# A change to a kernel

A Trainium2 kernel in raw Bass. Each change is traced through the code before it is run; then its result is given, and at the end why.

## The inputs

From the reference program:

~~~python
D_MODEL = 1024
BATCH = 1
SEQ = 256
DEPTH = 2
GRID_W = 64
CTX_LEN = 256
EPS = 1e-6
ROPE_THETA = 10000.0
F32 = jnp.float32
A_HEADS = 4
A_QK_DIM = 64
A_V_DIM = 2 * A_QK_DIM
A_WIDTH = A_HEADS * A_V_DIM
A_PROJ = 2 * (A_HEADS * 2 * A_QK_DIM) + A_WIDTH
Q_BLOCK = 128
B_HEADS = 8
B_HEAD = 64
B_WIDTH = B_HEADS * B_HEAD
B_DECAY_LORA = 64
B_AAA_LORA = 64
B_GATE_LORA = 128
B_GN_EPS = 64e-5
B_PROJ = 3 * B_WIDTH + B_DECAY_LORA + B_AAA_LORA + B_GATE_LORA
C_HEADS = 8
C_HEAD = 64
C_WIDTH = C_HEADS * C_HEAD
C_GROUPS = 2
C_REP = C_HEADS // C_GROUPS
C_STATE = 128
C_CONV = 5
C_CHUNK = 128
C_CONV_DIM = C_WIDTH + 2 * C_GROUPS * C_STATE
C_PROJ = C_WIDTH + C_CONV_DIM + 2 * C_HEADS
D_HEADS = 4
D_KEY = 64
D_VAL = 128
D_WIDTH = D_HEADS * D_VAL
D_GATE_LORA = 16
D_GATE_TAU = 16.0
D_CHUNK = 64
D_PROJ = 2 * D_HEADS * D_KEY + 2 * D_WIDTH + D_GATE_LORA
MLP_HIDDEN = 4 * D_MODEL
EVEN_IN = A_PROJ + B_PROJ
ODD_IN = C_PROJ + D_PROJ
MIX_WIDTH = A_WIDTH + B_WIDTH
def setup_inputs(seed=0):
    out = dict(first_inputs(seed))
    for name, value in second_inputs(seed + 1).items():
        if name != "x":
            out[name + "_2"] = value
    return out
def setup_inputs(seed=0):
    import zlib
    import numpy as np
    out = dict(_drawn_inputs(seed))
    spreads = {}
    factors = {'l0_norm1': 3.296,
     'l0_lam_q1': 4.634,
     'l0_lam_q2': 64.0,
     'l0_lam_k2': 4.171,
     'l0_subln': 10.654,
     'l0_w2_f': 8.0,
     'l0_w2_b': 8.0,
     'l0_a0': 8.0,
     'l0_k_k': 10.434,
     'l0_k_a': 3.922,
     'l0_lnx_w': 7.284,
     'l0_lnx_b': 43.844,
     'l1_conv_b': 6.772,
     'l1_d_skip': 200.0,
     'l1_ssm_norm': 28.752,
     'l1_gk_b_f': 8.0,
     'l1_gk_b_b': 8.0,
     'l1_gla_norm': 43.996,
     'sink_2': 8.0,
     'l0_norm2': 3.631,
     'l1_norm2': 5.185,
     'l1_dt_bias_f': 26.616,
     'l1_dt_bias_b': 29.624,
     'l1_a_log_b': 26.816,
     'l1_a_log_f': 8.0}
    for name, (base, spread) in spreads.items():
        noise = np.random.default_rng([zlib.crc32(name.encode()), seed]).standard_normal(out[name].shape)
        drawn = base * np.exp(spread * noise) if base else spread * noise
        out[name] = __import__('jax').numpy.asarray(drawn.astype(out[name].dtype))
    for name, factor in factors.items():
        out[name] = (out[name] * factor).astype(out[name].dtype)
    return out
~~~

## The kernel

This version passes the check below. Parts that the changes do not touch are left out, as marked.

~~~python
from contextlib import ExitStack
import numpy as np
import concourse.bass as bass
from concourse import mybir
F32 = mybir.dt.float32
F32R = mybir.dt.float32r
I32 = mybir.dt.int32
ALU = mybir.AluOpType
ACT = mybir.ActivationFunctionType
LOG_EXP = "natural_log_exp_and_others"
AX_X = mybir.AxisListType.X
P = 128
D = 1024
KT = D // P
LAT = 256
TOK = 512
# ... lines 17 to 19 left out
FF = 2816
SLOTS = 4
SW = 256
EPS = 1e-6
# ... lines 24 to 26 left out
C_IDENT, C_ONES, C_BLK, C_LE, C_GE = (P * n for n in range(5))
# ... lines 28 to 135 left out
class Stage:
    def __init__(self, net, name):
        self.net, self.nc, self.name, self.sems = net, net.nc, name, []
    def sem(self, what):
        s = self.nc.alloc_semaphore(f"{self.name}_{what}")
        self.sems.append(s)
# ... lines 142 to 147 left out
        return self
    def __exit__(self, *failed):
# ... lines 150 to 157 stand in the diff
class Chain:
    def __init__(self, engine, sem):
        self.engine, self.sem, self.n = engine, sem, 0
# ... lines 161 to 168 left out
    def until(self, n):
        self.engine.wait_ge(self.sem, n)
class Weights:
    def __init__(self, loops, tail, slot, kts=(KT,) * SLOTS, depth=1):
        self.loops, self.tail, self.slot, self.kts, self.depth = loops, tail, slot, kts, depth
        self.total, self.at = SLOTS * loops + tail, 0
# ... lines 175 to 177 left out
    def place(self, q):
# ... lines 179 to 181 left out
    def first(self):
# ... lines 183 to 200 left out
class Net:
    def __init__(self, nc, ctx, ins, out):
# ... lines 203 to 212 left out
        self.PT = sb("PT", [P, 32, TOK])
        self.OT = sb("OT", [P, KT, TOK])
# ... lines 215 to 232 left out
        self.HR, self.OR = (self.rounded(name, [P, KT, TOK]) for name in ("HT", "OT"))
        self.PR = self.rounded("PT", [P, 32, TOK])
        self.RINGR = self.rounded("RING", [P, SLOTS, KT * SW])
        self.XR = self.rounded("XT", [P, KT, TOK])
        self.SCR = self.rounded("SC", [P, 4 * KT * SW])
        self.ps = [ctx.enter_context(nc.psum_tensor(f"bank{b}", [P, 512], F32)) for b in range(8)]
# ... lines 239 to 243 left out
    def const(self, at, width=P):
        return self.CONST[:, at:at + width]
    def eps(self, value):
        at = C_EPS + EPSILONS.index(value)
        return self.CONST[:, at:at + 1]
# ... lines 249 to 277 left out
class Operand:
    def __init__(self, high, low, whole=None):
        self.high, self.low, self.whole = high, low, whole
    def tiles(self):
        return self.whole.shape[1]
# ... lines 283 to 291 left out
class Modulation:
    FIRST, HOSTED, ALL = 8, 16, 48
    def __init__(self, net, ctx):
        self.net, self.nc = net, net.nc
        self.summed, self.copied, self.folded = (ctx.enter_context(net.nc.semaphore(f"mod_{what}"))
                                                 for what in ("summed", "copied", "folded"))
        self.views = [net.ins[f"l{n}_mod_w"].rearrange("(t k) (n m) -> n k t m", k=P, m=SW) for n in range(2)]
        self.c = self.window(0)
        self.rows = net.SC[:, 8700:8956]
        self.sums = net.ps[7][:, 0:SW]
        self.columns = net.ps[7][:, 256:512].rearrange("p (t n) -> p t n", n=2)
        self.batch_columns = net.ps[7][:, 256:512].rearrange("p (b m n) -> p b m n", m=2, n=32)
        self.batches, self.done = [], 0
        self.base = list(net.ring_base)
# ... lines 306 to 311 left out
        s, half = n % SLOTS, self.ALL // 2
# ... lines 313 to 326 left out
    def add(self, pe, n):
        b, s = self.batch(n), n % SLOTS
        slots = self.batches[b]
        if n == slots[0] and b:
            self.fold(pe, b - 1)
        pe.wait_ge(self.net.ring_loaded[s], 16 * (n // SLOTS + 1) + self.base[s])
        for i in range(2):
            for j in range(4):
                kt, group = 4 * i + j, slice(32 * j, 32 * j + 32)
                last = self.nc.tensor.matmul(self.sums[group, :], self.window(n - slots[0])[:, kt, :],
                                             self.net.RING[:, s, SW * kt:SW * kt + SW], start=(n == slots[0] and i == 0),
                                             stop=(n == slots[-1] and i == 1))
        last.then_inc(self.summed, 1)
    def copy(self, act, b):
# ... lines 341 to 343 left out
        act.activation(self.rows, self.sums, ACT.Copy).then_inc(self.copied, 1)
# ... lines 345 to 351 left out
    def biases(self, dve):
        half = self.ALL // 2
        dve.wait_ge(self.folded, self.count(len(self.batches) - 1))
        for slots in self.batches:
            b = self.batch(slots[0])
            for some in (range(slots[0], min(slots[-1] + 1, half)), range(max(slots[0], half), slots[-1] + 1)):
                if some:
                    of = 2 * (some[0] - slots[0])
                    sums = self.batch_columns[:, b, :, of:of + 2 * len(some)].rearrange("p m (i j) -> p m i j", j=2)
                    into = self.net.MOD[:, 2 * some[0]:2 * some[-1] + 2, :].rearrange("p (i m) j -> p m i j", m=2)
                    at = COL[f"l{some[0] // half}_mod_b"] + 2 * (some[0] % half)
                    bias = self.net.PAR[:, at:at + 2 * len(some)].rearrange("p (i m) -> p m i", m=2)
                    for m in range(2):
                        last = self.nc.vector.tensor_tensor(into[:, m], sums[:, m],
                                                            bias[:, m].unsqueeze(2).to_broadcast([P, len(some), 2]), ALU.add)
        return last
    def bias(self, dve, first, last):
        dve.wait_ge(self.folded, last + 1)
        count, layer = 2 * (last + 1 - first), 2 * first // 48
        at = COL[f"l{layer}_mod_b"] + 2 * first - 48 * layer
        return self.nc.vector.tensor_tensor(self.net.MOD[:, 2 * first:2 * last + 2, :], self.columns[:, 0:count, :],
                                            self.net.PAR[:, at:at + count].unsqueeze(2).to_broadcast([P, count, 2]),
                                            ALU.add)
    def gain(self, layer, half):
        net, gain, at = self.net, COL[f"l{layer}_norm{half + 1}"], 48 * layer + 24 * half + 8
        return self.nc.vector.scalar_tensor_tensor(net.AFF[:, 2 * layer + half], net.MOD[:, at:at + 8, :], 1.0,
                                                   net.PAR[:, gain:gain + 8].unsqueeze(2).to_broadcast([P, KT, 2]),
                                                   ALU.add, ALU.mult)
class Part:
    def __init__(self, net, st, name, w, x, before=None, parted=False, banks=8):
        self.net, self.w, self.x, self.before, self.parted, self.banks = net, w, x, before, parted, banks
        self.first_bank = (before.first_bank + before.tiles) % banks if before else 0
        self.high_ready, self.split_ready, self.used, self.taken = (
            st.sem(f"{name}_{what}") for what in ("high_ready", "split_ready", "used", "taken"))
        self.total = w.total
        self.tiles = 2 * self.total // w.depth
        self.base = list(net.ring_base)
        net.spent(w)
    def tile(self, q, m):
        return 2 * (q // self.w.depth) + m
    def bank(self, q, m, tokens=None):
        tile = self.tile(q, m)
        apart = self.parted and tile >= self.tiles - 2 and tokens == Lead.TOKENS[1]
        return self.net.ps[4 + m if apart else (self.first_bank + tile) % self.banks]
    def released(self, tile):
        if not self.parted:
            return tile + 1
        return 2 * tile + 2 if tile < self.tiles - 2 else self.tiles + tile + 1
    def fetch_all(self, sp, following):
        feed(self.net, sp, self.w, lambda q: (self.used, 2 * q + 2), following)
    def high(self, act, q, m):
        net, s, count = self.net, self.w.place(q), self.w.kts[q % SLOTS]
# ... lines 404 to 407 left out
        elif self.before:
            act.wait_ge(self.before.used, 2 * self.before.w.last_in(s) + m + 1)
        act.activation(net.high4(s, m)[:, 0:count, :], net.ring_half(net.RING, s, m, count),
                       ACT.Copy).then_inc(self.high_ready, 1)
    def low(self, dve, q, m):
        net, s, count = self.net, self.w.place(q), self.w.kts[q % SLOTS]
        whole, low = (net.ring_half(ring, s, m, count) for ring in (net.RING, net.RINGR))
        dve.wait_ge(self.high_ready, 2 * q + m + 1)
        net.nc.vector.tensor_tensor(low, whole, net.high4(s, m)[:, 0:count, :].bitcast(F32),
                                    ALU.subtract).then_inc(self.split_ready, 1)
    def ready(self, pe, q, m):
        tile = self.tile(q, m)
        pe.wait_ge(self.split_ready, 2 * q + m + 1)
        if q % self.w.depth == 0:
            if tile >= self.banks:
                pe.wait_ge(self.taken, self.released(tile - self.banks))
            elif self.before:
                pe.wait_ge(self.before.taken, self.before.released(self.before.tiles - self.before.banks + tile))
    def passes(self, q, m, kt, tokens, start=None, stop=None):
        net, s, depth, bank = self.net, self.w.place(q), self.w.depth, self.bank(q, m, tokens)
        turn = q % SLOTS
        at = sum(self.w.kts[turn - turn % depth:turn]) + kt
# ... lines 430 to 436 left out
    def half(self, pe, q, m, tokens, wait=None):
# ... lines 438 to 443 left out
class Lead:
    TOKENS = (slice(0, LAT), slice(LAT, TOK))
    def __init__(self, net, st, layer, half):
        self.net, self.layer, self.half = net, layer, half
        name = f"lead{layer}{half}"
        self.lat_done, self.squared, self.summed, self.rstd_ready, self.scaled, self.high_ready, self.split_ready = (
            st.sem(f"{name}_{what}") for what in ("lat_done", "squared", "summed", "rstd_ready", "scaled",
                                                  "high_ready", "split_ready"))
        self.pool_own, self.act_own = st.sem(f"{name}_pool_own"), st.sem(f"{name}_act_own")
        self.sums, self.square = net.LORA[:, 0, :], net.LORA[:, 1, :]
        self.rstd, self.total = net.SC[:, 8192:8704], net.ps[6]
    def squares(self, pool, part):
        link = Chain(pool, self.pool_own)
        order = [(t, j) for t in range(KT - 2) for j in range(2)] + [(KT - 2, 0), (KT - 1, 0), (KT - 2, 1), (KT - 1, 1)]
        for n, (t, j) in enumerate(order):
            tokens = self.TOKENS[j]
            x, square, sums = self.net.XT[:, t, tokens], self.square[:, tokens], self.sums[:, tokens]
# ... lines 461 to 474 left out
    def roots_and_highs(self, act, between=None):
        net, link = self.net, Chain(act, self.act_own)
        for j, tokens in enumerate(self.TOKENS):
# ... lines 478 to 480 left out
            for t in range(KT):
                act.wait_ge(self.scaled, KT * j + t + 1)
                act.activation(net.OR[:, t, tokens], net.HT[:, t, tokens], ACT.Identity,
                               bias=self.shift(t, j)).then_inc(self.high_ready, 1)
# ... lines 485 to 488 left out
    def scale(self, dve, t, j):
        net, tokens = self.net, self.TOKENS[j]
        net.nc.vector.scalar_tensor_tensor(net.HT[:, t, tokens], net.XT[:, t, tokens],
                                           net.AFF[:, 2 * self.layer + self.half, t, j:j + 1], self.rstd[:, tokens],
                                           ALU.mult, ALU.mult).then_inc(self.scaled, 1)
    def low(self, dve, t, j):
        net, tokens = self.net, self.TOKENS[j]
        dve.wait_ge(self.high_ready, KT * j + t + 1)
        net.nc.vector.scalar_tensor_tensor(net.HR[:, t, tokens], net.HT[:, t, tokens], self.shift(t, j),
                                           net.OR[:, t, tokens].bitcast(F32), ALU.add,
                                           ALU.subtract).then_inc(self.split_ready, 1)
# ... lines 500 to 508 left out
def first_mlp_stage(net, w_out, w_ups, w_downs, w_in, in_order, in_widths):
    nc = net.nc
    HT, PT, OT = net.HT[:, :, :], net.PT[:, :, :], net.OT[:, :, :]
    HR, PR, OR = net.HR[:, :, :], net.PR[:, :, :], net.OR[:, :, :]
    normed = Operand(OR, HR)
    hidden = Operand(PR[:, 0:16, :], PR[:, 16:32, :], PT[:, 16:32, :])
    everything = slice(0, TOK)
    lats, rest = Lead.TOKENS
    with Stage(net, "first_mlp") as st:
        mixed = Part(net, st, "out0", w_out, Operand(HR, OR, OT), parted=True)
        up0 = Part(net, st, "up0_0", w_ups[0], normed, mixed)
        down0 = Part(net, st, "down0_0", w_downs[0], hidden, up0)
        up1 = Part(net, st, "up0_1", w_ups[1], normed, down0)
        down1 = Part(net, st, "down0_1", w_downs[1], hidden, up1, parted=True)
# ... lines 523 to 708 left out
class OddInputs:
    def __init__(self, net, st, odd):
        self.net, self.odd, self.ssd, self.gla = net, odd, SsdMemory(net), GlaMemory(net)
# ... lines 712 to 721 left out
        self.down = net.G2[0:48, :]
# ... lines 723 to 725 left out
        self.bias = lambda d, t: net.par("l1_gk_b_f" if d == 0 else "l1_gk_b_b", t)
        whole = [net.PT[:, 30, :], net.PT[:, 31, :], net.SC[:, 8192:8704], net.SC[:, 8704:9216]]
        self.sums = ([v.rearrange("p (s m) -> p s m", m=LAT) for v in whole] +
                     [net.PT[:, t:t + n, LAT:TOK] for t, n in ((20, 2), (22, 2), (10, 1), (11, 1))])
# ... lines 730 to 732 left out
        net, nc, ssd = self.net, self.net.nc, self.ssd
# ... lines 734 to 774 left out
        self.chain(act.activation(gate, gate, ACT.Exp, scale=-1.0))
        act.activation(gate, gate, ACT.Ln, bias=1.0).then_inc(self.log_ready, 1)
    def on_act(self, act, q):
        net, ssd = self.net, self.ssd
# ... lines 779 to 802 left out
        net, width = self.net, self.ssd.widths[t]
        slot, half = (2, t - 6) if t >= 6 else (4 + t // 2, t % 2)
# ... lines 805 to 833 left out
    def on_dve(self, dve, link, q):
        net, ssd = self.net, self.ssd
# ... lines 836 to 868 left out
        elif q == 7:
            self.convolve(dve, link, 3)
            self.sum_logs(dve, link, 0)
        elif q == 8:
# ... lines 873 to 877 left out
            self.lows(dve, link, 1)
        elif q == 9:
# ... lines 880 to 895 stand in the diff
        of = self.y or self.x
        for t in range(KT - 2):
            pool.wait_ge(part.taken, t + 1)
            if t == 0:
                link(pool.tensor_tensor(self.sums, of[t], of[t], ALU.mult))
                continue
            link(pool.tensor_tensor(self.scratch, of[t], of[t], ALU.mult))
            step = pool.tensor_tensor(self.sums, self.sums, self.scratch, ALU.add)
            if t < KT - 3:
# ... lines 905 to 914 stand in the diff
        nc.tensor.matmul(total, ones, self.last_squares[0], start=False, stop=False)
        pe.wait_ge(self.last_square, 2)
# ... lines 917 to 927 stand in the diff
        dve.wait_ge(self.root_ready, 1)
        def scale(t):
            into = y[t] if y else x[t]
            step = vector.scalar_tensor_tensor(into, into, self.y_gains[t], self.r1, ALU.mult, ALU.mult)
            return link.later(step) if y else step.then_inc(self.renewed, 1)
        def low(t):
            dve.wait_ge(self.high_ready, t + 1)
# ... lines 935 to 947 stand in the diff
                between[t]()
        if self.gains:
            low(KT - 1)
    def highs(self, act, between={}):
        for t in range(KT):
            act.wait_ge(self.renewed, t + 1)
            act.activation(self.net.OR[:, t, 0:LAT], self.x[t], ACT.Copy, scale=self.gains[t]).then_inc(self.high_ready, 1)
            act.activation(self.squares[t], self.x[t], ACT.Square).then_inc(self.x_squared, 1)
            if t in between:
                between[t]()
    def add_second_squares(self, pool, link):
        pool.wait_ge(self.split_ready, KT)
        for t in range(1, KT):
            pool.wait_ge(self.x_squared, t + 1)
            step = pool.tensor_tensor(self.sums_2, self.squares[0] if t == 1 else self.sums_2, self.squares[t], ALU.add)
            if t < KT - 1:
                link(step)
            else:
# ... lines 966 to 972 stand in the diff
        self.net = net
        (self.rows_in, self.turned, self.copied, self.squared, self.summed_up, self.summed, self.root_ready) = (
            st.sem(f"memory_{what}") for what in ("rows_in", "turned", "copied", "squared", "summed_up", "summed",
                                                  "root_ready"))
        self.rows = net.XT[:, :, LAT:TOK]
        self.raw, self.sums = net.HT[:, :, LAT:TOK], net.G2[:, LAT:2 * LAT]
# ... lines 979 to 996 left out
    def square(self, act, f):
# ... lines 998 to 1000 left out
        act.activation(self.rows[:, f, :], self.raw[:, f, :], ACT.Square).then_inc(self.squared, 1)
# ... lines 1002 to 1018 left out
        act.activation(into, into, ACT.Exp, scale=-0.5).then_inc(self.root_ready, 1)
class RecallSplit:
    def __init__(self, net, st, layer):
        self.net, self.mem = net, SecondMemory(net)
        self.gains = [net.par("g_mem_2", KT * layer + t) for t in range(KT)]
        self.high_ready, self.split_ready = st.sem(f"memory{layer}_high_ready"), st.sem(f"memory{layer}_split_ready")
    def high(self, act, t):
        act.activation(self.net.XR[:, t, LAT:TOK], self.mem.memory[:, t, :], ACT.Copy,
                       scale=self.gains[t]).then_inc(self.high_ready, 1)
    def low(self, dve, t):
        dve.wait_ge(self.high_ready, t + 1)
        self.net.nc.vector.scalar_tensor_tensor(self.net.OR[:, t, LAT:TOK], self.mem.memory[:, t, :], self.gains[t],
# ... lines 1031 to 1038 stand in the diff
    def products(self, pe, renewal, recall_split):
        lats = slice(0, LAT)
        self.x = self.of_memory
        for q in range(2):
            for m in range(2):
                if q == 0 and m == 0:
                    self.ready(pe, q, m)
                    for kt in range(KT):
                        pe.wait_ge(recall_split.split_ready, 1 + kt)
                        step = self.passes(q, m, kt, lats)
                        if kt == 4:
                            renewal.sum_first(pe)
                    step.then_inc(self.used, 1)
                else:
                    self.half(pe, q, m, lats)
        self.x = self.of_x
        rows_side_by_side(pe, self, 2, renewal.split_ready, slots=1)
        for q in range(3, 7):
            for m in range(2):
                self.half(pe, q, m, lats)
                if q == 4 and m == 0:
                    renewal.sum_second(pe)
    def take(self, dve, q, m, renewal):
        net = self.net
        dve.wait_ge(self.used, 2 * q + m + 1)
        if q == 2 and m == 0:
            dve.wait_ge(renewal.root_ready, 2)
        net.nc.vector.tensor_tensor(net.PT[:, self.at(q, m), 0:LAT], self.bank(q, m)[:, 0:LAT],
                                    SecondMemory(net).memory_root if q < 2 else renewal.r2,
                                    ALU.mult).then_inc(self.taken, 1)
def rows_side_by_side(pe, part, q, split_ready, order=range(KT), slots=2):
    for n, kt in enumerate(order):
        pe.wait_ge(split_ready, n + 1)
# ... lines 1072 to 1083 left out
class Runner:
    def __init__(self, run):
        self.slots = [(part, q) for part in run for q in range(part.total)]
# ... lines 1087 to 1096 left out
def second_mlp_stage(net, w_out, w_up, w_down, w_in, following):
    nc, mem = net.nc, SecondMemory(net)
    HT, PT, OT = net.HT[:, :, :], net.PT[:, :, :], net.OT[:, :, :]
    HR, PR, OR, XR = net.HR[:, :, :], net.PR[:, :, :], net.OR[:, :, :], net.XR[:, :, :]
    lats, rest = slice(0, LAT), slice(LAT, TOK)
    gains = lambda name, layer: [net.par(name, KT * layer + t) for t in range(KT)]
    with Stage(net, "second_mlp") as st:
        mixed = Part(net, st, "out1", w_out, Operand(HR[:, :, lats], OR[:, :, lats], OT[:, :, lats]), banks=6)
        normed = Operand(OR[:, :, lats], HR[:, :, lats])
        up = Part(net, st, "up1", w_up, normed, mixed, banks=6)
        hidden = Operand(PR[:, :, lats], PR[:, :, rest], PT[:, :, rest])
        down = Part(net, st, "down1", w_down, hidden, up, banks=6)
        inward = SecondInput(net, st, "second_in0", w_in, normed, Operand(XR[:, :, rest], OR[:, :, rest]), down)
        run = [mixed, up, down, inward]
        runner = Runner(run)
        lead = LatentLead(net, st, 1, 1)
        renewal = Renewal(net, st, "renewal", gains("final_norm", 0), gains("g_pre_mix_2", 0))
        recall, recall_split = Recall(net, st), RecallSplit(net, st, 0)
# ... lines 1115 to 1119 left out
        at_up, at_down, at_in = mixed.total, mixed.total + up.total, mixed.total + up.total + down.total
# ... lines 1121 to 1154 left out
        def _(act):
# ... lines 1156 to 1163 left out
            for n, (part, q) in enumerate(runner.slots):
# ... lines 1165 to 1168 left out
                if n == at_up - 1:
                    for k in range(2):
                        act.wait_ge(mixed.taken, mixed.tiles - 1 + k)
# ... lines 1172 to 1174 left out
                if n == at_in - 1:
                    for k in range(2):
                        act.wait_ge(down.taken, down.tiles - 1 + k)
# ... lines 1178 to 1184 left out
                if part is up:
                    for m in range(2):
                        act.wait_ge(up.used, 2 * q + m + 1)
                        act.activation(hidden.whole[:, 2 * q + m, :], up.bank(q, m)[:, lats],
                                       ACT.Relu).then_inc(up.taken, 1)
# ... lines 1190 to 1273 left out
class LatentLead:
    def __init__(self, net, st, layer, half):
        self.net, self.layer, self.half = net, layer, half
        (self.sums_ready, self.last_square, self.summed, self.rstd_ready, self.scaled, self.high_ready,
         self.split_ready) = (st.sem(f"lead_{what}") for what in ("sums_ready", "last_square", "summed", "rstd_ready",
                                                                  "scaled", "high_ready", "split_ready"))
        self.x = [net.XT[:, t, 0:LAT] for t in range(KT)]
        self.sums = net.G2[:, 0:LAT]
        self.last_squares = [net.G2[:, LAT:2 * LAT], net.WDG[:, :, :].rearrange("p t m -> p (t m)")]
        self.scratch = net.LORA[:, 1, 0:LAT]
        self.rstd, self.total = net.SC[:, 8192:8448], net.ps[6][:, 0:LAT]
# ... lines 1285 to 1296 left out
    def square_last(self, act, n):
        act.activation(self.last_squares[n], self.x[KT - 2 + n], ACT.Square).then_inc(self.last_square, 1)
    def sum_up(self, pe):
        nc, ones = self.net.nc, self.net.const(C_ONES)
        pe.wait_ge(self.sums_ready, 1)
        nc.tensor.matmul(self.total, ones, self.sums, start=True, stop=False)
        pe.wait_ge(self.last_square, 1)
        nc.tensor.matmul(self.total, ones, self.last_squares[0], start=False, stop=False)
        pe.wait_ge(self.last_square, 2)
        nc.tensor.matmul(self.total, ones, self.last_squares[1], start=False, stop=True).then_inc(self.summed, 1)
    def root(self, act, link):
        act.wait_ge(self.summed, 1)
        link(act.activation(self.rstd, self.total, ACT.Ln, scale=1.0 / D, bias=self.net.eps(EPS)))
        act.activation(self.rstd, self.rstd, ACT.Exp, scale=-0.5).then_inc(self.rstd_ready, 1)
    def shift(self, t):
        return self.net.MOD[:, 48 * self.layer + 24 * self.half + t, 0:1]
    def highs(self, act, between={}):
        for t in range(KT):
            act.wait_ge(self.scaled, t + 1)
            act.activation(self.net.OR[:, t, 0:LAT], self.net.HT[:, t, 0:LAT], ACT.Identity,
                           bias=self.shift(t)).then_inc(self.high_ready, 1)
# ... lines 1318 to 1320 left out
        net, vector = self.net, self.net.nc.vector
# ... lines 1322 to 1333 left out
class SecondMixers:
    def __init__(self, net, st, layer, squares):
        self.net, self.nc, self.mem, self.layer, self.squares = net, net.nc, SecondMemory(net), layer, squares
# ... lines 1337 to 1350 left out
        self.rotated, self.parted, self.roped = sem("rotated"), sem("parted"), sem("roped")
# ... lines 1352 to 1360 left out
        self.scale = 64 ** -0.5
# ... lines 1362 to 1377 left out
    def on_pe(self, pe, between={}):
        net, nc, mem = self.net, self.nc, self.mem
# ... lines 1380 to 1409 left out
        halves = lambda pair: [(u, slice(64 * (u % 2), 64 * (u % 2) + 64)) for u in (2 * pair, 2 * pair + 1)]
# ... lines 1411 to 1472 left out
    def on_act(self, act, between={}):
        net, mem = self.net, self.mem
        def exps(u):
# ... lines 1476 to 1482 left out
            if self.has_sink(u):
                act.activation(mem.stat[:, u, 4:6], mem.stat[:, u, 0:2], ACT.Exp,
                               bias=self.heads[u][3]).then_inc(self.exp_ready, 1)
# ... lines 1486 to 1538 left out
        net, nc, mem = self.net, self.nc, self.mem
# ... lines 1540 to 1614 left out
def second_layer_stage(net, layer, w_out, w_ffn_in, w_ffn_out, w_in, following):
    nc, mem = net.nc, SecondMemory(net)
    PT, OT = net.PT[:, :, :], net.OT[:, :, :]
    HR, PR, OR, XR = net.HR[:, :, :], net.PR[:, :, :], net.OR[:, :, :], net.XR[:, :, :]
    lats, rest = slice(0, LAT), slice(LAT, TOK)
    gains = lambda name, n: [net.par(name, KT * n + t) for t in range(KT)]
    last = layer == 1
    groups = ((0, 1), (6, 7), (2, 3, 4, 5))
    order = [t for group in groups for t in group]
    group_gain = gains("g_grp_2", layer)
# ... lines 1625 to 1645 stand in the diff
        group_scaled, group_high, group_split = st.sem("group_scaled"), st.sem("group_high"), st.sem("group_split")
        gate_high, hidden_split = st.sem("gate_high"), st.sem("hidden_split")
        own, act_own, pool_own = st.sem("dve_own"), st.sem("act_own"), st.sem("pool_own")
        turned, copied, stored = st.sem("turned"), [st.sem(f"copied{a}") for a in range(2)], st.sem("stored")
        at_gates, at_down = out.total, out.total + gates.total
        at_in = at_down + down.total
# ... lines 1652 to 1666 left out
        def _(pool):
            link = Chain(pool, pool_own)
            pool.wait_ge(mixers.transform_taken, 6)
            add_pair(pool, 0, 1)
            pool.wait_ge(mixers.squared, 2)
# ... lines 1672 to 1678 stand in the diff
                fed.add_second_squares(pool, link)
        @st.tensor
        def _(pe):
            def sum_tile(g, t, first, last):
                step = nc.tensor.matmul(group_banks[g], net.const(C_ONES), mixed.squares[t], start=first, stop=last)
# ... lines 1684 to 1699 left out
            for q in range(2, out.total):
                for m in range(2):
                    out.half(pe, q, m, lats)
            mixed.sum_first(pe)
            rows_side_by_side(pe, gates, 0, mixed.split_ready)
# ... lines 1705 to 1711 stand in the diff
                    down.half(pe, q, m, lats, (hidden_split, sum(down.w.kts[:q]) + 1) if q < down.w.depth and m == 0
                              else None)
            if not last:
                inward.products(pe, fed, recall_split)
            else:
                fed.sum_first(pe)
                for t in range(KT):
                    pe.wait_ge(fed.renewed, t + 1)
                    if t == 0:
                        pe.wait_ge(down.taken, down.tiles)
# ... lines 1722 to 1727 left out
        def _(act):
            link = Chain(act, act_own)
            load_log_exp(net, act)
            def root(g):
                act.wait_ge(group_summed, g + 1)
                link(act.activation(group_roots[g], group_banks[g], ACT.Ln, scale=1.0 / (P * len(groups[g])),
                                    bias=net.eps(EPS)))
# ... lines 1735 to 1748 left out
            for n, (part, q) in enumerate(runner.slots):
# ... lines 1750 to 1753 left out
                if n == at_gates:
                    mixed.root_second(act, link)
# ... lines 1756 to 1763 stand in the diff
                        if q == 0 and m == 0:
                            net.log_exp_loaded = False
                        act.wait_ge(gates.taken, 2 * q + m + 1)
                        act.activation(whole, whole, ACT.Silu).then_inc(gate_high, 1)
                    elif part is down and q % part.w.depth == part.w.depth - 1:
                        act.wait_ge(down.used, 2 * q + m + 1)
                        tile = down.tile(q, m)
                        if tile >= KT - 2:
                            fed.square_last(act, m, down.bank(q, m)[:, lats])
                        act.activation(OT[:, tile, lats], down.bank(q, m)[:, lats], ACT.Copy).then_inc(down.taken, 1)
# ... lines 1774 to 1795 left out
        def _(dve):
# ... lines 1797 to 1821 left out
            for n, (part, q) in enumerate(runner.slots):
# ... lines 1823 to 1826 left out
                for m in range(2):
                    if part is gates and q % 2 == 0:
                        dve.wait_ge(gates.used, 2 * q + m + 1)
                        if q == 0 and m == 0:
                            dve.wait_ge(mixed.root_ready, 2)
                        nc.vector.tensor_tensor(hidden.whole[:, q + m, :], gates.bank(q, m)[:, lats], mixed.r2,
                                                ALU.mult).then_inc(gates.taken, 1)
                    elif part is gates:
                        low, top, whole = (v[:, q - 1 + m, :] for v in (hidden.low, hidden.high, hidden.whole))
                        dve.wait_ge(gates.used, 2 * q + m + 1)
                        dve.wait_ge(gate_high, q + m)
                        nc.vector.tensor_tensor(whole, whole, gates.bank(q, m)[:, lats], ALU.mult).then_inc(gates.taken, 1)
                        dve.wait_ge(gates.taken, 2 * q + m + 1)
# ... lines 1840 to 1863 left out
    of, into = (v.rearrange("p (s m) -> p s m", m=LAT) for v in (net.PT[:, 12 + t, :], neighbour_sums(net, t)))
# ... lines 1865 to 1867 left out
def first_stage(net, mod, w_in):
# ... lines 1869 to 1872 left out
    sums, roots = net.SC[:, 8960:8964], net.SC[:, 8964:8968]
# ... lines 1874 to 1877 left out
    HT, HR, OR = net.HT[:, :, :], net.HR[:, :, :], net.OR[:, :, :]
# ... lines 1879 to 1888 left out
    with Stage(net, "first") as st:
# ... lines 1890 to 1898 left out
        root_ready, root_spread, rstd_ready, normed, aff_ready = (st.sem("root_ready"), st.sem("root_spread"),
                                                                  st.sem("rstd_ready"), st.sem("normed"), st.sem("aff_ready"))
        shifted_by_dve, shifted_by_act, high_ready, split_ready = (
# ... lines 1902 to 1972 left out
            def add(k):
                pe.wait_ge(slot_in[k % 3], 16 * (k // 3 + 1))
                if k:
                    pe.wait_ge(mod.copied, k)
                for i in range(2):
                    for j in range(4):
                        kt, group = 4 * i + j, slice(32 * j, 32 * j + 32)
                        last = nc.tensor.matmul(mod.sums[group, :], mod.c[:, kt, :], landing[k % 3][:, SW * kt:SW * kt + SW],
                                                start=(i == 0), stop=(i == 1))
                last.then_inc(mod.summed, 1)
# ... lines 1983 to 2105 left out
        def _(act):
# ... lines 2107 to 2116 left out
            def operand(p):
# ... lines 2118 to 2120 left out
                for j, at in parts:
                    h = HT[:, t, at:at + LAT]
                    act.activation(h, h, ACT.Identity, scale=net.AFF[:, 0, t, j:j + 1],
                                   bias=net.MOD[:, t, j:j + 1]).then_inc(shifted_by_act, 1)
# ... lines 2125 to 2315 left out
    mixed = net.SC[:, 2048:3072].rearrange("p (b k) -> p b k", b=2)
# ... lines 2317 to 2320 left out
    scale = 64 ** -0.5
# ... lines 2322 to 2455 left out
        net.log_exp_loaded = True
def inverse_roots(net, act, own, ready, steps):
    load_log_exp(net, act)
    for n, (sem, value, into, of, scale, eps) in enumerate(steps):
        act.wait_ge(sem, value)
        step = act.activation(into, of, ACT.Ln, scale=scale, bias=eps)
# ... lines 2462 to 2466 left out
        act.activation(into, into, ACT.Exp, scale=-0.5).then_inc(ready, 1)
# ... lines 2468 to 2493 left out
        self.ones = net.const(C_ONES)
# ... lines 2495 to 2506 left out
        into, of = mem.cum_pairs[:, t, c, :], mem.sig_pairs[:, t, c, :]
        if d:
            into, of = into[:, ::-1], of[:, ::-1]
        last = nc.vector.tensor_tensor_scan(into, mem.ones, of, 0.0, ALU.mult, ALU.add)
# ... lines 2511 to 2514 left out
    first, second = (0, 1) if d == 0 else (1, 0)
# ... lines 2516 to 2526 left out
        c, after = order[j], order[j + 1]
        step = nc.vector.tensor_tensor(mem.far[:, :, c], mem.far[:, :, c], mids[:, :, after, first], ALU.add)
# ... lines 2529 to 2544 left out
        squared, normed, floor_ready, root_ready = (st.sem("squared"), st.sem("normed"), st.sem("floor_ready"),
                                                    st.sem("root_ready"))
# ... lines 2547 to 2980 left out
    nc, eps = net.nc, 64e-5
# ... lines 2982 to 3070 left out
    def __init__(self, net):
        sc = net.SC
        small = net.LORA[:, :, :].rearrange("p a m -> p (a m)")
        self.widths = [TOK if t < 6 else LAT for t in range(8)]
        (self.dt, self.la, self.cum, self.tot, self.to_end, self.e_cum, self.e_tot, self.x, self.e, self.s, self.s2,
         self.poly) = (small[:, 64 * n:64 * n + 64].rearrange("p (c h) -> p c h", h=16) for n in range(12))
        self.e_a = small[:, 768:784]
        self.xdt = sc[:, 1600:3648].rearrange("p (c d m) -> p c d m", c=2, d=2)
        self.state = sc[:, 3648:4672].rearrange("p (d m) -> p d m", d=2)
        self.cb = sc[:, 4672:5184].rearrange("p (d g m) -> p d g m", d=2, g=2)
        self.y = sc[:, 5184:6208].rearrange("p (c m) -> p c m", c=2)
        self.part = sc[:, 0:512]
        ht = net.HT[:, :, :].rearrange("p t m -> p (t m)")
        self.xtok = ht[:, 0:2048].rearrange("p (c m) -> p c m", c=NCH)
        self.btok = ht[:, 2048:3072].rearrange("p (c m) -> p c m", c=NCH)
        self.xw = net.OT[:, 0:6, :]
        self.att = [net.PT[:, 28:32, :].rearrange("p t (h m) -> p (t h) m", m=P),
                    sc[:, 6208:8256].rearrange("p (h m) -> p h m", m=P)]
class GlaMemory:
    def __init__(self, net):
        ring, sc = net.RING[:, :, :].rearrange("p s m -> p (s m)"), net.SC
        ht = net.HT[:, :, :].rearrange("p t m -> p (t m)")
        self.shift = ring[:, 0:2048].rearrange("p (d t c m) -> p d t c m", d=2, t=2, c=NCH)
        lat = lambda at: ring[:, at:at + 1024].rearrange("p (d t c m) -> p d t c m", d=2, t=2, c=2)
        self.q_in, self.k_in, self.q_state = lat(2048), lat(3072), lat(4096)
        half = lambda at: ring[:, at:at + 512].rearrange("p (d t c m) -> p d t c m", d=2, t=2, c=2)
        self.q_cross, self.k_cross = half(5120), half(5632)
        self.k_end = ring[:, 6144:8192].rearrange("p (d t c m) -> p d t c m", d=2, t=2, c=NCH)
        self.e_end = sc[:, 8512:8528].rearrange("p (d t c) -> p d t c", d=2, t=2)
        self.att = [v.rearrange("p (c h m) -> p c h m", c=2, h=4) for v in (sc[:, 512:1536], ht[:, 3072:4096])]
        self.vtok = [net.PT[:, t:t + 2, LAT:TOK] for t in (0, 2, 20, 22)]
        pt = net.PT[:, 24:32, :].rearrange("p t m -> p (t m)")
        self.cum = pt[:, 0:2048].rearrange("p (d t c m) -> p d t c m", d=2, t=2, c=NCH)
        self.low = pt[:, 2048:3072].rearrange("p (t m) -> p t m", t=2)
        self.state = pt[:, 2048:3072].rearrange("p (d c t m) -> p d c t m", d=2, c=2, t=2)
        self.ktok = pt[:, 3072:4096].rearrange("p (b m) -> p b m", b=4)
# ... lines 3107 to 3436 left out
        y_squared, y_summed, y_root_ready = st.sem("y_squared"), st.sem("y_summed"), st.sem("y_root_ready")
# ... lines 3438 to 3623 left out
    def __init__(self, net):
        small = net.PT[:, :, LAT:TOK]
        self.vtok = small[:, 0, :].rearrange("p (a m) -> p a m", a=2)
        self.mem_vtok = small[:, 1:3, :]
        self.stat = small[:, 3, 0:12 * 8].rearrange("p (h n) -> p h n", n=8)
        self.part = small[:, 4:9, :]
        self.spectrum_in = small[:, 9:13, :].rearrange("p (a t) (n m) -> p a t n m", a=2, n=2)
        self.spectrum = small[:, 13:15, :]
        self.prob = net.PT[:, 16:20, :].rearrange("p b (q k) -> p b q k", q=2)
        self.prob_t = net.PT[:, 20:24, :]
        self.share = net.PT[:, 15, :].rearrange("p (b m) -> p b m", b=2)
        self.k_swapped = net.PT[:, 14, 0:LAT]
        self.angle, self.turn = net.LORA[:, 1, 0:LAT], net.LORA[:, 1, LAT:2 * LAT]
        self.sin, self.cos = net.LORA[:, 0, 0:LAT], net.LORA[:, 0, LAT:2 * LAT]
        self.memory, self.memory_root = net.HT[:, :, LAT:TOK], net.SC[:, 8868:9124]
def swiglu_weights(w):
    gate, up = (w[:, o:o + FF].rearrange("(t k) (n m) -> n k t m", k=P, m=SW) for o in (0, FF))
# ... lines 3641 to 3644 left out
        net = Net(nc, ctx, ins, out)
        both, lat = (lambda i, s: TOK), (lambda i, s: LAT)
        w_in0 = columns(ins["l0_w_in"], 0, 3328)
        w_in1, in1_order, in1_widths = odd_projection(ins["l1_w_in"])
        w_out = [columns(ins[f"l{n}_w_out"], 0, D) for n in range(2)]
        half = HID // 2
# ... lines 3651 to 3655 left out
        w_ffn_in = [swiglu_weights(ins["w_ffn_in_2"][n]) for n in range(2)]
        w_ffn_out = [deep(ins["w_ffn_out_2"][n], (6, 6, 5, 5)) for n in range(2)]
        place = w_in2[0].total
# ... lines 3659 to 3678 left out
def kernel(**inputs):
# ... lines 3680 to 3684 left out
    ins = {name: nc.dram_tensor(f"in_{name}", a.shape, mybir.dt.from_np(a.dtype), kind="ExternalInput").ap()
# ... lines 3686 to 3690 left out
~~~

## The check

Each version is built for the chip and then run in the instruction-level simulator with its race detector on. The run must end, and the outputs must be finite and agree with the reference within bounds. A version can fail by a data race, a semaphore race, a deadlock, NaN or inf, wrong values, a read of memory that it has not written, or a refusal by the build. The simulator fills memory that was never written with NaN and refuses most reads of bytes that still belong to an earlier tile.

## Change 1, to the kernel above

~~~diff
--- before.py
+++ after.py
@@ -150,8 +150,11 @@
         self.block.__exit__(*failed)
         if failed[0]:
             return
-        for s in self.sems:
-            self.nc.gpsimd.sem_clear(s)
+        numbers = sorted(s.num for s in self.sems)
+        firsts = [n for n in numbers if n - 1 not in numbers]
+        lasts = [n for n in numbers if n + 1 not in numbers]
+        for first, last in zip(firsts, lasts):
+            self.nc.gpsimd.sem_clear(range(first, last + 1))
         for s in self.net.cleared:
             self.nc.release_semaphore(s)
         self.net.cleared = self.sems
@@ -880,16 +883,18 @@
             self.convolve(dve, link, 5)
             self.sum_logs(dve, link, 1)
 class Renewal:
-    def __init__(self, net, st, name, y_gains, gains, y=None):
+    def __init__(self, net, st, name, y_gains, gains, y=None, banks=(6, 7)):
         self.net, self.y, self.y_gains, self.gains = net, y, y_gains, gains
+        self.totals = [net.ps[b][:, 0:LAT] for b in banks]
         self.x = [net.XT[:, t, 0:LAT] for t in range(KT)]
         (self.sums_ready, self.last_square, self.summed, self.root_ready, self.renewed, self.high_ready,
-         self.split_ready, self.x_squared) = (
+         self.split_ready, self.x_squared, self.y_squared) = (
             st.sem(f"{name}_{what}") for what in ("sums_ready", "last_square", "summed", "root_ready", "renewed",
-                                                  "high_ready", "split_ready", "x_squared"))
+                                                  "high_ready", "split_ready", "x_squared", "y_squared"))
         self.sums, self.sums_2 = net.G2[:, 0:LAT], net.G2[:, LAT:2 * LAT]
         self.last_squares = [self.sums_2, net.WDG[:, :, :].rearrange("p t m -> p (t m)")]
         self.squares = [net.PT[:, 24 + t, 0:LAT] for t in range(KT)]
+        self.y_squares = [net.PT[:, 24 + t, LAT:TOK] for t in range(KT - 2)]
         self.scratch = net.LORA[:, 1, 0:LAT]
         self.r1, self.r2 = net.SC[:, 8192:8448], net.SC[:, 8448:8704]
     def add_first_squares(self, pool, link, part):
@@ -905,10 +910,23 @@
                 link(step)
             else:
                 step.then_inc(self.sums_ready, 1)
+    def square_tile(self, act, t, of):
+        if t < KT - 2:
+            act.activation(self.y_squares[t], of, ACT.Square).then_inc(self.y_squared, 1)
+        else:
+            self.square_last(act, t - KT + 2, of)
+    def add_tile_squares(self, pool, link):
+        for t in range(1, KT - 2):
+            pool.wait_ge(self.y_squared, t + 1)
+            step = pool.tensor_tensor(self.sums, self.y_squares[0] if t == 1 else self.sums, self.y_squares[t], ALU.add)
+            if t < KT - 3:
+                link(step)
+            else:
+                step.then_inc(self.sums_ready, 1)
     def square_last(self, act, n, of):
         act.activation(self.last_squares[n], of, ACT.Square).then_inc(self.last_square, 1)
     def sum_first(self, pe):
-        nc, ones, total = self.net.nc, self.net.const(C_ONES), self.net.ps[6][:, 0:LAT]
+        nc, ones, total = self.net.nc, self.net.const(C_ONES), self.totals[0]
         pe.wait_ge(self.sums_ready, 1)
         nc.tensor.matmul(total, ones, self.sums, start=True, stop=False)
         pe.wait_ge(self.last_square, 1)
@@ -917,11 +935,11 @@
         nc.tensor.matmul(total, ones, self.last_squares[1], start=False, stop=True).then_inc(self.summed, 1)
     def root_first(self, act, link):
         act.wait_ge(self.summed, 1)
-        link(act.activation(self.r1, self.net.ps[6][:, 0:LAT], ACT.Ln, scale=1.0 / D, bias=self.net.eps(EPS)))
+        link(act.activation(self.r1, self.totals[0], ACT.Ln, scale=1.0 / D, bias=self.net.eps(EPS)))
         act.activation(self.r1, self.r1, ACT.Exp, scale=-0.5).then_inc(self.root_ready, 1)
     def root_second(self, act, link):
         act.wait_ge(self.summed, 2)
-        link(act.activation(self.r2, self.net.ps[7][:, 0:LAT], ACT.Ln, scale=1.0 / D, bias=self.net.eps(EPS)))
+        link(act.activation(self.r2, self.totals[1], ACT.Ln, scale=1.0 / D, bias=self.net.eps(EPS)))
         act.activation(self.r2, self.r2, ACT.Exp, scale=-0.5).then_inc(self.root_ready, 1)
     def renew(self, dve, link, between={}):
         vector, x, y = self.net.nc.vector, self.x, self.y
@@ -935,13 +953,17 @@
             vector.scalar_tensor_tensor(self.net.HR[:, t, 0:LAT], x[t], self.gains[t],
                                         self.net.OR[:, t, 0:LAT].bitcast(F32), ALU.mult,
                                         ALU.subtract).then_inc(self.split_ready, 1)
+        def add(t):
+            link.until(scaled[t])
+            vector.tensor_tensor(x[t], x[t], y[t], ALU.add).then_inc(self.renewed, 1)
         scaled = {0: scale(0)}
+        if y:
+            add(0)
         for t in range(KT):
             if t + 1 < KT:
                 scaled[t + 1] = scale(t + 1)
-            if y:
-                link.until(scaled[t])
-                vector.tensor_tensor(x[t], x[t], y[t], ALU.add).then_inc(self.renewed, 1)
+            if y and t:
+                add(t)
             if self.gains and t:
                 low(t - 1)
             if t in between:
@@ -966,7 +988,7 @@
                 step.then_inc(self.sums_ready, 1)
     def sum_second(self, pe):
         pe.wait_ge(self.sums_ready, 2)
-        self.net.nc.tensor.matmul(self.net.ps[7][:, 0:LAT], self.net.const(C_ONES), self.sums_2, start=True,
+        self.net.nc.tensor.matmul(self.totals[1], self.net.const(C_ONES), self.sums_2, start=True,
                                   stop=True).then_inc(self.summed, 1)
 class Recall:
     def __init__(self, net, st):
@@ -1031,8 +1053,8 @@
                                                 self.net.XR[:, t, LAT:TOK].bitcast(F32), ALU.mult,
                                                 ALU.subtract).then_inc(self.split_ready, 1)
 class SecondInput(Part):
-    def __init__(self, net, st, name, w, x, memory, before):
-        super().__init__(net, st, name, w, x, before, banks=6)
+    def __init__(self, net, st, name, w, x, memory, before, banks=6):
+        super().__init__(net, st, name, w, x, before, banks=banks)
         self.of_x, self.of_memory = x, memory
     def at(self, q, m):
         return 2 * q + m + 10 if q < 2 else 2 * q + m - 4
@@ -1625,21 +1647,21 @@
     group_roots = [net.SC[:, 8192:8448], net.SC[:, 8448:8704], net.WDG[:, :, :].rearrange("p t m -> p (t m)")]
     group_banks = [net.ps[0][:, lats], net.ps[1][:, lats], net.ps[6][:, lats]]
     with Stage(net, f"second_layer{layer}") as st:
-        out = Part(net, st, "out", w_out, Operand(HR[:, :, lats], OR[:, :, lats], OT[:, :, lats]), banks=6)
+        out = Part(net, st, "out", w_out, Operand(HR[:, :, lats], OR[:, :, lats], OT[:, :, lats]), banks=7)
         normed = Operand(OR[:, :, lats], HR[:, :, lats])
         hidden = Operand(PR[:, :, lats], PR[:, :, rest], PT[:, :, rest])
-        gates = Part(net, st, "ffn_in", w_ffn_in, normed, out, banks=6)
-        down = Part(net, st, "ffn_out", w_ffn_out, hidden, gates, banks=6)
+        gates = Part(net, st, "ffn_in", w_ffn_in, normed, out, banks=7)
+        down = Part(net, st, "ffn_out", w_ffn_out, hidden, gates, banks=7)
         run = [out, gates, down]
         if not last:
-            inward = SecondInput(net, st, "second_in", w_in, normed, Operand(XR[:, :, rest], OR[:, :, rest]), down)
+            inward = SecondInput(net, st, "second_in", w_in, normed, Operand(XR[:, :, rest], OR[:, :, rest]), down, 7)
             run.append(inward)
             recall_split = RecallSplit(net, st, layer + 1)
         runner = Runner(run)
         mixed = Renewal(net, st, "mixed", gains("g_post_mix_2", layer), gains("g_pre_ffn_2", layer),
-                        [PT[:, t, lats] for t in range(KT)])
+                        [PT[:, t, lats] for t in range(KT)], (7, 7))
         fed = Renewal(net, st, "fed", gains("g_post_ffn_2", layer), None if last else gains("g_pre_mix_2", layer + 1),
-                      [OT[:, t, lats] for t in range(KT)])
+                      [OT[:, t, lats] for t in range(KT)], (7, 7))
         mixers = SecondMixers(net, st, layer, mixed.squares)
         group_summed, group_root = st.sem("group_summed"), st.sem("group_root")
         pair_added = st.sem("pair_added")
@@ -1672,7 +1694,7 @@
             add_pair(pool, 6, 7)
             pool.wait_ge(mixers.squared, 4)
             add_pair(pool, 2, 3)
-            mixed.add_first_squares(pool, link, out)
+            mixed.add_tile_squares(pool, link)
             mixed.add_second_squares(pool, link)
             fed.add_first_squares(pool, link, down)
             if not last:
@@ -1705,7 +1727,7 @@
             for q in range(2, gates.total):
                 for m in range(2):
                     gates.half(pe, q, m, lats)
-                    if q == 2 and m == 0:
+                    if q == 2 and m == 1:
                         mixed.sum_second(pe)
             for q in range(down.total):
                 for m in range(2):
@@ -1756,8 +1778,7 @@
                 for m in range(2):
                     if part is out:
                         act.wait_ge(out.used, 2 * q + m + 1)
-                        if out.tile(q, m) >= KT - 2:
-                            mixed.square_last(act, m, out.bank(q, m)[:, lats])
+                        mixed.square_tile(act, out.tile(q, m), out.bank(q, m)[:, lats])
                         act.activation(PT[:, 2 * q + m, lats], out.bank(q, m)[:, lats], ACT.Copy).then_inc(out.taken, 1)
                     elif part is gates and q % 2 == 0:
                         whole = hidden.whole[:, q + m, :]
~~~

### Trace

1. The hunks in order.
 - `Stage.__exit__`: one `sem_clear` per run of consecutive semaphore numbers instead of one per semaphore.
 - `Renewal.__init__`: `totals` taken from `banks=(6, 7)`, a new semaphore `y_squared`, and `y_squares` = PT[24..29, 256:512].
 - `square_tile` and `add_tile_squares` are new: ACT squares every tile and Pool only adds.
 - `sum_first`, `root_first`, `root_second`, `sum_second`: use `totals`.
 - `renew`: `add(0)` moves before `scale(1)`.
 - `SecondInput`: takes `banks`.
 - `second_layer_stage`: all Parts have 7 banks, both renewals have totals in bank 7, Pool calls `add_tile_squares`, `sum_second` moves from gates (2,0) to (2,1), and ACT calls `square_tile`.

2. Clears. For numbers 10,11,12,20: `firsts` = [10,20], `lasts` = [12,20], and the ranges are 10..12 and 20..20. Each range holds only the stage's own semaphores, since a run breaks at any absent number. The clears still follow `self.block.__exit__`, and release still lags one stage through `net.cleared`. Whether `sem_clear` takes a range is not printed; nothing shown speaks against it. The growth is one semaphore per Renewal, two in this stage.

3. Does PT[24..29, 256:512] belong to someone else?
 - `hidden.whole` is PT[:, :, rest], but FF = 2816 is 22 tiles, so indices 0..21.
 - SecondMemory holds rest halves 0..14 plus tiles 15 and 16..23.
 - `squares` lies in the lats halves of 24..31, and `inward.at` yields 0..13, lats.
 - The new region is therefore disjoint from every printed user. It is an fp32 SBUF destination with a PSUM source, which ACT may read.

4. Pool counts. `add_tile_squares` runs t = 1..5.
 - t=1 waits `y_squared` ≥ 2 and adds squares 0 and 1. t=3 waits ≥ 4 and adds to `sums`. t=5 waits ≥ 6 and, being KT-3, increments `sums_ready` to 1.
 - ACT makes exactly six `y_squared` increments, for tiles 0..5, in tile order on one strict FIFO queue.
 - Tiles 6 and 7 give `square_last` index 0 and 1, equal to the old m.
 - Steps 1..4 pass through `link`, as the old accumulations did, so each sum is complete before the next reads it.

5. Waits lost with `add_first_squares`: Pool's `out.taken` ≥ t+1 for t = 0..5. Does DVE's in-place scale of PT[t, lats] still follow ACT's Copy?
 - DVE waits `root_ready` ≥ 1, incremented by the Exp in `root_first`.
 - That Exp waits `summed`, which needs `last_square` = 2, the Square of tile 7. Copies 0..6 precede that Square on ACT.
 - Copy 7 follows it and must precede the Exp. If `root_first` follows the out tile loop in ACT's program, the FIFO puts Copy 7 first; the call's line is left out, though the diff leaves it in place, and tile 7 never had a Pool wait.
 - Pool no longer reads PT[t, lats] here, so a read hazard has gone too.

6. Bank release. Square and Copy both read `out.bank`, and only Copy increments `taken`. ACT is strict FIFO, so Copy's completion comes after Square's read.

7. Bank arithmetic with 7 banks (0..6).
 - Out: 8 tiles, first 0. Tile 6 is in bank 6; tile 7 is in bank 0 and waits `taken` ≥ 1, tile 0.
 - Gates: first 8%7 = 1. Tile t waits out released(8-7+t) = t+2, that is out tile t+1, whose bank is (t+1)%7, the same bank. The last such t is 6, waiting for 8.
 - Gates has 2·22 = 44 tiles if each of the 11 column blocks gives a gate and an up slot. Down then starts at 45%7 = 3 and waits for gates tile 37+t, bank (38+t)%7 = (3+t)%7. The identity holds for any count.
 - Down's 8 tiles put inward's first at 4; inward tile 0 waits for down tile 1, bank 4.

8. Bank 6 was `group_banks[2]`. Out tile 6 has no `taken` wait for it. PE reaches `out.half(3, 0)` after the side-by-side slots, whose `pe.wait_ge(split_ready, n + 1)` runs to 8. The last group's split needs its scale, which needs `group_roots[2]`, whose Ln read bank 6. That orders the overwrite.

9. Bank 7 is used four times. Is each write after the previous read?
 - mixed second sum: waits `sums_ready` ≥ 2; Pool gives it after `split_ready` = 8, hence after `root_ready` 1 and the first Ln.
 - fed first sum: needs `down.taken` tiles, hence gates tiles, the first of which waits `mixed.root_ready` 2, after the second Ln.
 - fed second sum: the same chain through `fed.renewed`.
 - No Part uses bank 7, so the sum issued inside inward's open group at kt 4 clears no accumulating bits.
 - The mixers' own use of bank 7 is not printed. Their results feed all eight splits before `mixed.sum_first`.

10. `sum_second` at (2,1): deadlock? PE must finish gates tile 5 first. Its bank 6 needs out tile 6, `taken` ≥ 7, which ACT gave before the gates loop. No gates tile need be taken, since 5 < 7. The split of slot 2, half 1 must precede ACT's `root_second` at `n == at_gates` and DVE's `root_ready` ≥ 2 wait. The old position already needed slot 2, half 0 split ahead of those points, so look-ahead reaches this slot. Whether it covers both halves sits in left-out lines; a whole-slot look-ahead suffices, and no printed line splits one half alone.

11. `renew`: with y, scale 0, add 0 (until scaled[0]), scale 1, then t=1: scale 2, add 1, low 0; at t=7: add 7, low 6, and low 7 after. `renewed` rises 1..8 in order. `low(0)` waits `high_ready` 1, which needs `renewed` 1, already issued. With no y, `add` is never called and increments stay in `scale`. No cycle forms.

12. `fed` still uses `add_first_squares` with `scratch`. Its first write of G2[0:256] waits `down.taken` ≥ 1, well after mixed's matmul read `sums`. The second MLP's Renewal keeps banks 6 and 7 beside Parts of 6 banks.

13. Weighing: no printed line yields a fault. The riskiest new access is the shared bank 7, closed by `pe.wait_ge(self.sums_ready, 2)` and the chain behind it; the later `sum_second` is second, resting on an unseen look-ahead. The forecast is a pass.

Verdict before the run: it passes the check (chance of passing: 85 in 100).

### Result

The version passed the check. It also gave the right result on a Trainium2 chip.

## Why change 1 passed

A near version failed with a data race:

~~~text
PsumBankConflict: PSUM bank conflict (core 0): DVE READ(bank4) and the earlier PE WRITE(bank4) both use PSUM bank 4, partitions 0-31, and nothing orders them: the earlier instruction is PE instruction #9579 and engine DVE is only synchronized with PE instructions through #9551.
Prior Instruction I-13953 :  PE Matmult out=[dt.float32@bank4_set+256:[[512, 128], [1, 256]]] in=[dt.float32r@OT_rounded_72_set+512:[[4096, 128], [1, 256]], dt.float32r@SC_rounded_76_set+2176:[[8192, 128], [1, 128]]] start_tensor_calc=False stop_tensor_calc=False tile_size=(128, 128) tile_position=(0, 0) 
[cut]
~~~

From that version to this one (the hunks that bear on the fault; 5 others are left out):

~~~diff
--- before.py
+++ after.py
@@ -382,7 +382,6 @@
                                                    ALU.add, ALU.mult)
 class Part:
-    def __init__(self, net, st, name, w, x, before=None, parted=False, banks=8, halves=False):
+    def __init__(self, net, st, name, w, x, before=None, parted=False, banks=8):
         self.net, self.w, self.x, self.before, self.parted, self.banks = net, w, x, before, parted, banks
-        self.whole_banks = banks // 2 if halves else banks
         self.first_bank = (before.first_bank + before.tiles) % banks if before else 0
         self.high_ready, self.split_ready, self.used, self.taken = (
@@ -397,7 +396,5 @@
         tile = self.tile(q, m)
         apart = self.parted and tile >= self.tiles - 2 and tokens == Lead.TOKENS[1]
-        place = 4 + m if apart else (self.first_bank + tile) % self.banks
-        half = place // self.whole_banks
-        return self.net.ps[place % self.whole_banks][:, LAT * half:] if half else self.net.ps[place]
+        return self.net.ps[4 + m if apart else (self.first_bank + tile) % self.banks]
     def released(self, tile):
         if not self.parted:
@@ -428,5 +425,5 @@
             if tile >= self.banks:
                 pe.wait_ge(self.taken, self.released(tile - self.banks))
-            elif self.before and self.before.tiles + tile >= self.before.banks:
+            elif self.before:
                 pe.wait_ge(self.before.taken, self.before.released(self.before.tiles - self.before.banks + tile))
     def passes(self, q, m, kt, tokens, start=None, stop=None):
@@ -1056,6 +1054,6 @@
                                                 ALU.subtract).then_inc(self.split_ready, 1)
 class SecondInput(Part):
-    def __init__(self, net, st, name, w, x, memory, before):
-        super().__init__(net, st, name, w, x, before, banks=12, halves=True)
+    def __init__(self, net, st, name, w, x, memory, before, banks=6):
+        super().__init__(net, st, name, w, x, before, banks=banks)
         self.of_x, self.of_memory = x, memory
     def at(self, q, m):
@@ -1126,9 +1124,9 @@
     gains = lambda name, layer: [net.par(name, KT * layer + t) for t in range(KT)]
     with Stage(net, "second_mlp") as st:
-        mixed = Part(net, st, "out1", w_out, Operand(HR[:, :, lats], OR[:, :, lats], OT[:, :, lats]), banks=12, halves=True)
+        mixed = Part(net, st, "out1", w_out, Operand(HR[:, :, lats], OR[:, :, lats], OT[:, :, lats]), banks=6)
         normed = Operand(OR[:, :, lats], HR[:, :, lats])
-        up = Part(net, st, "up1", w_up, normed, mixed, banks=12, halves=True)
+        up = Part(net, st, "up1", w_up, normed, mixed, banks=6)
         hidden = Operand(PR[:, :, lats], PR[:, :, rest], PT[:, :, rest])
-        down = Part(net, st, "down1", w_down, hidden, up, banks=12, halves=True)
+        down = Part(net, st, "down1", w_down, hidden, up, banks=6)
         inward = SecondInput(net, st, "second_in0", w_in, normed, Operand(XR[:, :, rest], OR[:, :, rest]), down)
         run = [mixed, up, down, inward]
@@ -1650,19 +1648,19 @@
     group_banks = [net.ps[0][:, lats], net.ps[1][:, lats], net.ps[6][:, lats]]
     with Stage(net, f"second_layer{layer}") as st:
-        out = Part(net, st, "out", w_out, Operand(HR[:, :, lats], OR[:, :, lats], OT[:, :, lats]), banks=12, halves=True)
+        out = Part(net, st, "out", w_out, Operand(HR[:, :, lats], OR[:, :, lats], OT[:, :, lats]), banks=7)
         normed = Operand(OR[:, :, lats], HR[:, :, lats])
         hidden = Operand(PR[:, :, lats], PR[:, :, rest], PT[:, :, rest])
-        gates = Part(net, st, "ffn_in", w_ffn_in, normed, out, banks=12, halves=True)
-        down = Part(net, st, "ffn_out", w_ffn_out, hidden, gates, banks=12, halves=True)
+        gates = Part(net, st, "ffn_in", w_ffn_in, normed, out, banks=7)
+        down = Part(net, st, "ffn_out", w_ffn_out, hidden, gates, banks=7)
         run = [out, gates, down]
         if not last:
-            inward = SecondInput(net, st, "second_in", w_in, normed, Operand(XR[:, :, rest], OR[:, :, rest]), down)
+            inward = SecondInput(net, st, "second_in", w_in, normed, Operand(XR[:, :, rest], OR[:, :, rest]), down, 7)
             run.append(inward)
             recall_split = RecallSplit(net, st, layer + 1)
         runner = Runner(run)
         mixed = Renewal(net, st, "mixed", gains("g_post_mix_2", layer), gains("g_pre_ffn_2", layer),
-                        [PT[:, t, lats] for t in range(KT)])
+                        [PT[:, t, lats] for t in range(KT)], (7, 7))
         fed = Renewal(net, st, "fed", gains("g_post_ffn_2", layer), None if last else gains("g_pre_mix_2", layer + 1),
-                      [OT[:, t, lats] for t in range(KT)])
+                      [OT[:, t, lats] for t in range(KT)], (7, 7))
         mixers = SecondMixers(net, st, layer, mixed.squares)
         group_summed, group_root = st.sem("group_summed"), st.sem("group_root")
~~~

The change could most easily have broken where banks are handed out. `ready` waits for the tile `self.banks` back, and `bank` gives `self.net.ps[... (self.first_bank + tile) % self.banks]`. With 7 banks each tile has a bank to itself, so the tile waited for is its last occupant. Between Parts the arithmetic agrees: gates tile t waits for out tile t+1, and both use bank (t+1)%7. The totals stay outside, in bank 7.

The near version used `banks=12, halves=True`: places p and p+6 were two halves of one bank, while `ready` waited only for the tile 12 places back. A tile could be written while the one 6 places back was still being read. The message shows this: PE writes `bank4_set+256`, the upper half, and DVE reads bank 4, partitions 0-31, synchronized only through PE #9551 while the write is #9579. The message does not print DVE's instruction; it is likely a gates read or `take` of the lower half.

The deciding rule is in the message and agrees with the Trainium skill's PSUM page: engines conflict by bank and quadrant, even at disjoint columns. The passing line `return self.net.ps[...]`, without halves, removes the sharing.

The trace in hindsight. Step 3 is too wide where it calls the new region disjoint from every printed user: `GlaMemory` takes `net.PT[:, 24:32, :]` and `SsdMemory` takes `net.PT[:, 28:32, :]`, whole tiles that cover it. `second_layer_stage` uses neither in its printed lines, so the conclusion holds for this stage only. Step 7 decided it: its recount holds (gates first bank 1, down 45%7 = 3, inward 4, equal banks on both sides of every wait). It did not consider two tiles in one bank, which this version does not have. Step 2 left open whether `sem_clear` takes a range; the pass settles that for the builder. Step 5 rested on the left-out call of `root_first`, step 8 on the left-out group scaling, step 9 on the mixers' unseen use of bank 7, and step 10 on the unseen look-ahead; the pass, and the right result on the chip, speak for each in this program.

To carry over. When a change alters how many PSUM places tiles rotate through, check that the tile each wait names is the last user of the whole bank, not merely of the same columns.
